# A change to a kernel

A Trainium2 kernel in raw Bass. Each change is traced through the code before it is run; then its result is given, and at the end why.

## The inputs

From the reference program:

~~~python
D_MODEL = 1024
BATCH = 1
SEQ = 512
DEPTH = 2
CHUNK = 64
Q_BLOCK = 128
RMS_EPS = 1e-6
ROPE_THETA = 500000.0
MLA_ROPE_THETA = 10000.0
MACARON_WEIGHT = 0.5
N_MOD = 9
D_FF = 2816
FOX_HEADS = 8
FOX_HD = 64
FOX_GATE_BIAS = 3.0
DSA_HEADS = 8
DSA_HD = 64
DSA_ROT = DSA_HD // 4
IDX_HEADS = 4
IDX_HD = 64
IDX_ROT = IDX_HD // 4
DSA_TOPK_MAX = 256
MLA_HEADS = 8
MLA_NOPE = 128
MLA_ROPE = 64
MLA_V = 128
MLA_Q_LORA = 384
MLA_KV_LORA = 256
MLA_DOWN = MLA_Q_LORA + MLA_KV_LORA + MLA_ROPE
HYB_SIZES = (FOX_HEADS * FOX_HD, FOX_HEADS * FOX_HD, FOX_HEADS * FOX_HD, FOX_HEADS,
             DSA_HEADS * DSA_HD, DSA_HEADS * DSA_HD, DSA_HEADS * DSA_HD,
             IDX_HEADS * IDX_HD, IDX_HEADS, IDX_HD)
HYB_IN = sum(HYB_SIZES)
HYB_OUT = FOX_HEADS * FOX_HD + DSA_HEADS * DSA_HD
N_EVEN = (DEPTH + 1) // 2
N_ODD = DEPTH // 2
D_FF_2 = 4 * D_MODEL
EPS = 1e-6
NEG_BIG = -1e30
M_HEADS = 4
M_DIM = D_MODEL // 16
M_WIDTH = M_HEADS * M_DIM
M_CONV = 4
M_CHUNK = 128
def setup_inputs(seed=0):
    out = dict(first_inputs(seed))
    for name, value in second_inputs(seed + 1).items():
        if name != "x":
            out[name + "_2"] = value
    return out
def setup_inputs(seed=0):
    import zlib
    import numpy as np
    out = dict(_drawn_inputs(seed))
    spreads = {}
    factors = {'norm_g': 5.083,
     'fox_b_f': 3.504,
     'mla_q_norm': 8.0,
     'mla_kv_norm': 8.0,
     'mlstm_norm_g_2': 8.0,
     'diff_q_norm_g_2': 7.515,
     'diff_k_norm_g_2': 7.57,
     'diff_subln_g_2': 4.37,
     'hgrn_lb_param_2': 3.283,
     'hgrn_norm_g_2': 8.0}
    for name, (base, spread) in spreads.items():
        noise = np.random.default_rng([zlib.crc32(name.encode()), seed]).standard_normal(out[name].shape)
        drawn = base * np.exp(spread * noise) if base else spread * noise
        out[name] = __import__('jax').numpy.asarray(drawn.astype(out[name].dtype))
    for name, factor in factors.items():
        out[name] = (out[name] * factor).astype(out[name].dtype)
    return out
~~~

## The kernel

This version passes the check below. Parts that the changes do not touch are left out, as marked.

~~~python
import math
from contextlib import ExitStack
import numpy as np
import concourse.bass as bass
from concourse import mybir
F32 = mybir.dt.float32
F32R = mybir.dt.float32r
I32 = mybir.dt.int32
U32 = mybir.dt.uint32
ALU = mybir.AluOpType
ACT = mybir.ActivationFunctionType
AX = mybir.AxisListType
P = 128
T = 512
NB = T // P
# ... lines 16 to 33 left out
DIFF_H = 4
# ... lines 35 to 52 left out
COFF2, NCONST2 = _offsets(CONSTS2)
# ... lines 54 to 77 left out
class Chain:
# ... lines 79 to 87 left out
    def __call__(self, ins):
        self.n += 1
        ins.then_inc(self.sem, 1)
        self.eng.wait_ge(self.sem, self.n if self.it is None else self.it * self.per + self.n)
# ... lines 92 to 95 left out
        self.cut = 0
# ... lines 97 to 100 left out
        self.wo = False
        self.seen = {}
    def got(self, name, n=1):
        self.seen[name] = self.seen.get(name, 0) + n
        self.eng.wait_ge(self.sems(name), self.seen[name])
# ... lines 106 to 129 left out
XQ, XK, XO, AQ, AK, HQ, HF, HG, GI, GF, XV, AV, HV, SP = 0, 2, 4, 6, 10, 14, 16, 18, 20, 21, 22, 24, 28, 30
def build(nc, x, small, consts, consts2, pos, adab, w, out):
    with ExitStack() as ctx:
        sems = {}
        def s(name):
            if name not in sems:
                sems[name] = ctx.enter_context(nc.semaphore(name))
            return sems[name]
        place = {}
# ... lines 139 to 147 left out
        big = sb("big", [P, 32, T])
        wk = sb("wk", [P, 6, T])
        tabs = sb("tabs", [P, 4, T])
        ring = sb("ring", [P, RING, SLAB])
        S = sb("S", [P, 2, T])
        E = sb("E", [P, 4, T])
        ET = sb("ET", [P, 2, T])
        ada_in = sb("ada_in", [P, 2, DC * 256])
# ... lines 156 to 174 left out
        Z = nc.alloc_sbuf_tensor_at("Z", [P, 4, T], F32, offset=place["rt"])
# ... lines 176 to 181 left out
        big_r = over("big_r", [P, 32, T], "big")
# ... lines 183 to 185 left out
        cst2 = ada_in[:, :, :].rearrange("p a b -> p (a b)")
        gate_raw = cst2[:, NCONST2:NCONST2 + 64 * DEPTH].rearrange("p (l f c j) -> p l f c j", l=DEPTH, f=2, j=4)
        gate_flat = cst2[:, NCONST2:NCONST2 + 64 * DEPTH].rearrange("p (l i) -> p l i", l=DEPTH)
        gate_w = nc.alloc_sbuf_tensor_at("gate_w", [P, DEPTH, GATE_W], F32R, offset=place["ada_in"] + 4 * (NCONST2 + P))
        def gate_weights(l, c):
            return gate_w[:, l, 4 * c:4 * c + P]
        LP = [ctx.enter_context(nc.psum_tensor(f"LP{i}", [P, 2, T], F32)) for i in range(2)]
        XBS = ctx.enter_context(nc.psum_tensor("XB", [P, 4, T], F32))
# ... lines 194 to 201 stand in the diff
            return selw[:, 21 - i:21 - i + rows]
        def halves_of(i):
            return sel40[0:40, i * P:(i + 1) * P]
        def qk_rows(i, r=slice(0, 40)):
            return big[r, 26 + i, :]
        def qk_parts(i, r=slice(0, 40)):
# ... lines 208 to 214 stand in the diff
        def memory_step(n):
            return n % 2, n // 2
        def gate_row(i):
            return big[0:4, (GI, GF)[i], :] if i < 2 else tmp[0:4, (i - 2) // 2, T * (i % 2):T * (i % 2) + T]
        def gate_rest(i):
            return big[32 * i:32 * i + 4, 27 + i, :]
        RQ, RKV = tabs[:, 0, :], tabs[:, 1, :]
        def latent_root(i, b=0, n=NB):
            return st[:, 16 + 4 * i + b:16 + 4 * i + b + n]
        def latent_high(c):
            return big_r[:, KN + c, :] if c < CKV else kv_high[:, c - CKV, :]
        def latent_squares(c):
            return Z[:, c, :] if c < 4 else tmpf[:, 1024:1536]
        AD = tmp[:, :, :].rearrange("p a (b t) -> p (a b) t", t=T)
        OD = [tabs[:, 0:3, :].rearrange("p a b -> p (a b)").rearrange("p (j t) -> p j t", j=2),
              wk[:, 0:3, :].rearrange("p a b -> p (a b)").rearrange("p (j t) -> p j t", j=2)]
        def cc(name, a=0, n=None):
            t, (o, wd) = (cst, COFF[name]) if name in COFF else (cst2, COFF2[name])
            return t[:, o + a:o + (wd if n is None else a + n)]
        rt4 = st[:, 54:58]
        R = tabs[:, 3, :]
        mean4, first4 = st[:, 0:4], st[:, 8:12]
        def square_home(c, late, second=False):
            if second:
                return tabs[:, 2 + c % 2, :] if c else rt[:, :]
# ... lines 240 to 244 left out
        def cum_tile(hh):
            return big[:, IQ + hh - 4, :] if hh >= 4 else (rt[:, :], rstd[:, :], tabs[:, 0, :], tabs[:, 1, :])[hh]
# ... lines 247 to 265 left out
        def blk(b):
            return slice(b * P, (b + 1) * P)
        def half(i):
            return slice(64 * (i % 2), 64 * (i % 2) + 64)
# ... lines 270 to 337 left out
        def first_ada(eng, a):
            if a < FIRST:
                eng.wait_ge(s(f"ada_first{a}"), 16)
            else:
                eng.wait_ge(s(f"ada_in{a % 2}"), 16)
# ... lines 343 to 345 left out
        def _(sp):
            pl = Place(sp, s)
            def load_ada(a, it):
# ... lines 349 to 354 left out
                sp.dma_start(ada_in[:, a % 2, :], src).then_inc(s(f"ada_in{a % 2}"), 16)
# ... lines 356 to 378 left out
            for name, n, width, _, _ in ORDER:
                n_ada = beside(pl, name)
                if name == consts2_at:
                    sp.wait_ge(s("ada_summed"), N_ADA)
                    sp.dma_start(cst2[:, 0:NCONST2], consts2).then_inc(s("const2_in"), 16)
# ... lines 384 to 408 left out
        def _(pe):
            pl = Place(pe, s)
            def mm(o, lhsT, rhs, start=True, stop=True):
                return pe.matmul(o, lhsT=lhsT, rhs=rhs, start=start, stop=stop)
# ... lines 413 to 496 left out
            def fill_heads(n, times):
                if times and pl.head + n // NB > 1:
                    pe.wait_ge(s("o_taken"), pl.head + n // NB - 1)
# ... lines 500 to 576 left out
            def diff_attention(l, score, val, beside):
                n_units = DIFF_H * NB
                u0, p0, h0 = 2 * l * n_units, pl.prob, pl.head
                for n in range(n_units + 3):
# ... lines 581 to 597 left out
                    if n >= 3:
                        i = n - 3
                        hh, qb = divmod(i, NB)
                        if qb == 0 and h0 + hh >= 2:
                            pe.wait_ge(s("o_taken"), h0 + hh - 1)
# ... lines 603 to 632 left out
            def index_products(first):
# ... lines 634 to 636 left out
                for n in range(first, first + 2):
# ... lines 638 to 640 left out
                    mm(idx_bank(n), big[half(i), IQ + i // 2, blk(qb)],
                       big[half(i), IK, 0:(qb + 1) * P]).then_inc(s("idx_done"), 1)
# ... lines 643 to 677 left out
            def duo_attention(pairs, scores, val, beside=None, wide=False):
                n_steps = pairs * NB
                for n in range(n_steps + 3):
# ... lines 681 to 696 left out
                    if n >= 3:
                        k, (g, qb) = pl.duo + n - 3, divmod(n - 3, NB)
                        if qb == 0 and wide:
                            pe.wait_ge(s("o_taken"), pl.head + 2 * g)
                        elif qb == 0 and pl.head + g >= 2:
                            pe.wait_ge(s("o_taken"), pl.head + g - 1)
# ... lines 703 to 728 left out
            pe.wait_ge(s("o_taken"), pl.head)
# ... lines 730 to 787 left out
            pe.wait_ge(s("o_taken"), pl.head)
# ... lines 789 to 792 left out
            for l in range(DEPTH):
# ... lines 794 to 899 left out
                def memory_scores(n):
                    cp, b = memory_step(n)
                    if n >= 2:
                        pe.wait_ge(s("ms_ready"), u0 + n - 1)
                    for j in range(2):
                        last = mm(LP[(n + 1) % 2][:, j, 0:T - b * P], big[half(j), XK + cp, blk(b)],
                                  big[half(j), XQ + cp, b * P:T])
                    last.then_inc(s("mqk_done"), 1)
                def spread_gate_rows(heads):
                    for i, hh in enumerate(heads):
                        last = mm(LP[1][:, i, :], cc("ident")[0:4, hh:hh + 1].to_broadcast([4, P]), gate_row(1))
                    last.then_inc(s("g_ready"), 1)
                def beside_maps(n):
# ... lines 913 to 919 left out
                    if n == 13:
                        pe.wait_ge(s("g_taken"), 2 * l + 2)
                        pl.got("em_rows")
                        for b in range(NB):
                            last = mm(LP[1][:, 0, 4 * b:4 * b + 4], gate_row(0)[:, blk(b)], cc("ident")[0:4, 0:4])
                        last.then_inc(s("em_cols"), 1)
                    if n == 16:
                        pe.wait_ge(s("em_taken"), l + 1)
                        pl.got("conv_silu", 4)
                        memory_scores(0)
# ... lines 930 to 933 left out
                diff_attention(l, diff_score, lambda hh, b: av[:, b, blk(hh)], beside_maps)
                def weighted(n):
                    cp, b = memory_step(n)
                    pe.wait_ge(s("ms_ready"), u0 + n + 1)
                    sn = (S, ET)[n % 2]
                    for j in range(2):
                        hh = 2 * cp + j
                        mm(XB[cp][half(j), b * P:T], xv[:, b, 64 * hh:64 * hh + 64], sn[:, j, 0:T - b * P],
                           start=b == 0, stop=b == NB - 1)
                    for j in range(2):
                        rows = slice(32 * (2 * cp + j), 32 * (2 * cp + j) + 32)
                        last = mm(XB[2][rows, b * P:T], cc("ones", 0, 32), sn[:, j, 0:T - b * P],
                                  start=b == 0, stop=b == NB - 1)
# ... lines 947 to 986 stand in the diff
                    slot, p = slab % RING, group % 2
                    high, rest = w_high(pl.cut + k, DC * 256), w_lo[:, slot, :]
                    if chunks[0] == 2:
                        pe.wait_ge(s(f"lin_taken{p}"), group // 2)
                        if BESIDE[pl.cut + k]:
                            pe.wait_ge(s("wo_cut"), wo_cuts(pl.cut + k))
                        else:
                            pe.wait_ge(s("w_cut"), normal_cuts(pl.cut + k))
                    for c in chunks:
                        u_high, u_rest = src(c)
                        for f in range(2):
                            o, cols = LP[p][:, f, :], slice(c * 256 + f * P, c * 256 + f * P + P)
                            mm(o, high[:, cols], u_high, start=c == 2, stop=False)
                            mm(o, rest[:, cols], u_high, start=False, stop=False)
# ... lines 1001 to 1007 stand in the diff
                last.then_inc(s("den_cols"), 1)
                out_products(0, range(5, DC))
                pl.got("num_squared")
                for b in range(NB):
                    for cp in range(2):
# ... lines 1013 to 1018 stand in the diff
                    for b in range(NB):
                        for j in range(2):
                            last = mm(XB[2 + cp][half(j), blk(b)], mem_col(cp, j, b).to_broadcast([P, 64]), cc("ident"))
                last.then_inc(s("num_spread"), 1)
                out_products(1, range(6, DC))
                out_products(0, range(2))
                out_products(1, range(2))
                for k in (2, 3):
                    out_products(k, (2, 3, 4, 5, 6, 7, 0, 1))
                pl.cut += WIDTH[f"wo{l}"][0]
                pl.slab += WIDTH[f"wo{l}"][0]
                pl.group += WIDTH[f"wo{l}"][0]
                pl.wo = True
# ... lines 1032 to 1036 left out
        def _(act):
            pl = Place(act, s)
            def f(o, i, fn, **kw):
                return act.activation(o, i, fn, **kw)
            def high(q, it=0):
# ... lines 1042 to 1046 left out
                f(used_part(q, w_high(q, width)), used_part(q, ring[:, slot, 0:width]), ACT.Copy).then_inc(s("w_high"), 1)
            def high_quarter(q, i):
# ... lines 1049 to 1051 left out
                f(quarter(w_high(q, width), i), quarter(ring[:, slot, :], i), ACT.Copy).then_inc(s("wo_high"), 1)
            def high_mixed(name, c, n=1):
                o = mixed_high(name, c)
                if n == 1:
                    f(o, u[:, c, :], ACT.Copy).then_inc(s("mix_high"), 1)
                else:
                    f(big_r[:, AV + c:AV + c + n, :], u[:, c:c + n, :], ACT.Copy).then_inc(s("mix_high"), n)
# ... lines 1059 to 1078 left out
            def high_input(dst, shift=None):
                for c in range(DC):
                    act.wait_ge(s("u_scaled"), pl.tu + c + 1)
                    if shift is None:
                        f(dst[:, c, :], u[:, c, :], ACT.Copy).then_inc(s("u_high"), 1)
# ... lines 1084 to 1087 left out
            def late_chunk(c, gains, twice):
                f(u_hi2[:, c, :], h[:, c, :], ACT.Copy, scale=gains[:, c:c + 1]).then_inc(s("u_high"), 1)
                if c >= 3:
                    act.wait_ge(s("sq_added"), pl.seen.get("sq_added", 0) + c - 2)
                f(square_home(c, True), h[:, c, :], ACT.Square).then_inc(s("h_squared"), 1)
                if twice:
                    if c >= 3:
                        act.wait_ge(s("second_added"), c - 2)
                    f(square_home(c, True, True), h[:, c, :], ACT.Square, scale=sp_("final_g", c)).then_inc(s("seconds"), 1)
# ... lines 1097 to 1104 left out
            def late_rms(gains, per=1, cut_at=(7,), twice=False):
# ... lines 1106 to 1118 left out
                f(rt4, XB[1][:, 0:NB], ACT.Sqrt, scale=1.0 / D, bias=cc("eps")).then_inc(s("rt_ready"), 1)
                pl.norm += 1
                if twice:
                    pl.got("second_mean")
                    f(mean4, mean4, ACT.Sqrt, bias=cc("eps")).then_inc(s("second_root"), 1)
            def hrms(per=1, cut_at=(7,)):
# ... lines 1125 to 1143 left out
                f(rt4, XB[1][:, 0:NB], ACT.Sqrt, scale=1.0 / D, bias=cc("eps")).then_inc(s("rt_ready"), 1)
# ... lines 1145 to 1166 left out
            def angles(k):
                for i in range(4) if k == DC - 1 else ():
                    pl.got("ang_ready")
                    f(tabs[:, i, :], big[:, ANGLES[i], :], ACT.Sin).then_inc(s("tab_ready"), 1)
            def diff_attention(l, beside):
                n_units = DIFF_H * NB
                u0, p0 = 2 * l * n_units, pl.prob
                for n in range(n_units + 2):
# ... lines 1175 to 1183 left out
                    if n >= 2:
# ... lines 1185 to 1188 left out
                        f(ET[:, i % 2, 0:W], XB[3][:, 0:W], ACT.Copy).then_inc(s("pt_done"), 1)
                    beside(n)
                pl.prob += n_units
            def duo_attention(pairs, beside=None, behind=None):
                n_steps = pairs * NB
                for n in range(n_steps + 2):
                    if n >= 2:
# ... lines 1196 to 1200 left out
                        f(pt[:, :, 0:W], LP[1][:, :, 0:W], ACT.Copy).then_inc(s("duo_pt"), 1)
# ... lines 1202 to 1222 left out
            def index_relus(first):
                for n in range(first, first + 2):
                    act.wait_ge(s("idx_done"), n + 1)
                    f(idx_bank(n), idx_bank(n), ACT.Relu, scale=0.125).then_inc(s("idx_relu"), 1)
            def hyb_take(k):
                g, c = pl.group + k, 2 * HYB_ORDER[k]
                act.wait_ge(s("lin_done"), pl.slab + k + 1)
                if c == IK:
# ... lines 1231 to 1236 left out
                    f(big[64:128, IK, :], o[0:64, :], ACT.Copy).then_inc(s(f"lin_taken{g % 2}"), 1)
# ... lines 1238 to 1240 left out
            def gates_and_index(k, it):
# ... lines 1242 to 1246 left out
                if k == 2:
                    pl.got("gate_abs")
                    f(hyb_row(2), hyb_row(2), ACT.Exp, scale=-1.0).then_inc(s("scalar_chain"), 1)
                    pl.got("scalar_chain")
                    f(gate_logs, hyb_row(2), ACT.Ln, bias=1.0).then_inc(s("gate_ln"), 1)
            def take_gates(first, banks):
                for i, bank in enumerate(banks):
                    act.wait_ge(s("cum_spread"), first + i + 1)
                    f(cum_tile(first + i), bank[:, :], ACT.Copy).then_inc(s("cum_taken"), 1)
# ... lines 1256 to 1280 left out
            def latent_square(k, it):
# ... lines 1282 to 1286 left out
                f(o, LP[(first + k) % 2][:, 0:n, :], ACT.Square).then_inc(s("latent_squared"), 1)
            def round_latents(k):
                act.wait_ge(s(f"lin_taken{(first + k) % 2}"), (first + k) // 2 + 1)
                for c in ((0, 1), (2, 3), (4,))[k]:
                    f(latent_high(c), big[:, c, :], ACT.Copy).then_inc(s("latent_high"), 1)
# ... lines 1292 to 1314 left out
            for l in range(DEPTH):
# ... lines 1316 to 1320 left out
                def squares_of(k, it):
                    k += 1
                    if 1 <= k < 5:
                        act.wait_ge(s("lin_done"), pl.slab + k)
                        c = 22 + 2 * ((k - 1) % 2)
                        f(big[:, c:c + 2, :], LP[(first + k) % 2][:, :, :], ACT.Square).then_inc(s("qk_squared"), 1)
                        c = AQ + 2 * k - 2
                        gains = sp_("qn", l) if k < 3 else key_gain(l)
                        f(big[:, c:c + 2, :], LP[(first + k) % 2][:, :, :], ACT.Copy, scale=gains)\
                            .then_inc(s(f"lin_taken{(first + k) % 2}"), 1)
                    if k == 1:
                        f(gate_rest(0), XB[2][64:68, :], ACT.Copy)
                        f(gate_rest(1), XB[2][96:100, :], ACT.Copy).then_inc(s("gates_moved"), 1)
# ... lines 1334 to 1346 left out
                def behind_slab(k):
                    if k == 2:
                        qk_root(0)
                    if k == 4:
                        pl.got("gate_abs")
                        f(gate_row(4), gate_row(4), ACT.Exp, scale=-1.0).then_inc(s("scalar_chain"), 1)
                        pl.got("scalar_chain")
                        f(gate_row(4), gate_row(4), ACT.Ln, bias=1.0).then_inc(s("gate_ln"), 1)
                        qk_root(1)
                    if k == 5:
                        slab_taken(k)
                        f(big[:, SP:SP + 2, :], big[:, HF:HF + 2, :], ACT.Sigmoid, scale=-1.0).then_inc(s("scalar_chain"), 1)
# ... lines 1359 to 1367 left out
                    if k == 7:
                        pl.got("em_log")
                        f(gate_row(0), gate_row(0), ACT.Exp, scale=-1.0).then_inc(s("em_rows"), 1)
# ... lines 1371 to 1386 left out
                def square_head(g, home):
                    act.wait_ge(s("o_taken"), o0 + g + 1)
                    f(home, u[:, 2 + g, :], ACT.Square).then_inc(s("mix_squared"), 1)
                def memory_exp(n):
# ... lines 1391 to 1394 left out
                    for j in range(2):
                        hh = 2 * cp + j
                        f(E[:, 2 * (n % 2) + j, 0:T - b * P], Z[:, hh, b * P:T], ACT.Exp,
                          bias=tokw[:, 4 * b + hh:4 * b + hh + 1]).then_inc(s("me_done"), 1)
                def beside_maps(n):
                    if n == 9:
                        pl.got("h_mix")
                        f(tabs[:, 0:2, :], u[:, 6:8, :], ACT.Square).then_inc(s("mix_squared"), 1)
                        square_head(0, wk[:, 0, :])
                    if n in (10, 12):
                        pl.got("g_ready")
                        f(Z[:, n - 10:n - 8, :], LP[1][:, :, :], ACT.Copy).then_inc(s("g_taken"), 1)
                    if n == 13:
                        square_head(1, wk[:, 1, :])
                    if n == 16:
                        square_head(2, wk[:, 2, :])
                        act.wait_ge(s("probs_done"), pl.prob + DIFF_H * NB - 1)
                        memory_exp(0)
                diff_attention(l, beside_maps)
                act.wait_ge(s("probs_done"), pl.prob)
                memory_exp(1)
                square_head(3, tabs[:, 2, :])
                high_quarter(pl.cut, 0)
# ... lines 1418 to 1438 stand in the diff
                high(pl.cut + 3)
                pl.got("mix_ready")
                high_mixed(f"wo{l}", 0, 2)
                pl.slab += WIDTH[f"wo{l}"][0]
                pl.group += WIDTH[f"wo{l}"][0]
                pl.cut += WIDTH[f"wo{l}"][0]
                late_rms(sp_("norm2", l * DC, DC), 2, (4, 6))
                for part in "ab":
                    g0 = pl.group
                    pl.low += 8
                    def square(k, it):
                        p = (g0 + k) % 2
                        act.wait_ge(s(f"lin_taken{p}"), at((g0 + k) // 2 + 1, it, RING // 2))
                        f(tmp[:, p, :], tmp[:, p, :], ACT.Square).then_inc(s("silu_done"), 1)
                    layer(f"up{l}{part}", square)
                    layer(f"down{l}{part}", last=part == "b")
        @block.gpsimd
        def _(gp):
            pl = Place(gp, s)
            def rest(q, it=0):
                slab, width = CUT_SLABS[q]
                gp.wait_ge(s("w_high"), at(normal_cuts(q), it, RING))
                gp.tensor_tensor(used_part(q, w_lo[:, slab % RING, 0:width]), used_part(q, ring[:, slab % RING, 0:width]),
                                 used_part(q, w_high(q, width)).bitcast(F32), ALU.subtract).then_inc(s("w_cut"), 1)
# ... lines 1463 to 1561 left out
            def rope(k, it):
# ... lines 1563 to 1565 left out
                for c in HYB_TURN[k] if k < len(HYB_TURN) else ():
# ... lines 1567 to 1569 left out
                    gp.tensor_tensor(big[:, 22 + r % 2, :], big[:, c, :], tabs[:, 1, :], ALU.mult).then_inc(s("rope_cos"), 1)
# ... lines 1571 to 1626 left out
        def _(dve):
            pl = Place(dve, s)
            link = Chain(dve, s("vector_chain"))
            tt, ts, stt = dve.tensor_tensor, dve.tensor_scalar, dve.scalar_tensor_tensor
            def ada_acc_(a, it, amid=None, slot=0):
# ... lines 1632 to 1634 left out
                else:
                    dve.wait_ge(s(f"ada_in{a % 2}"), at(16 * (a // 2 - FIRST // 2 + 1), it, 16 * RING // 2))
# ... lines 1637 to 1665 left out
            def take(name, body, before=None):
                n = WIDTH[name][0]
                n_ada = beside(pl, name)
                def one(k, it):
# ... lines 1670 to 1688 left out
            def root_total():
                dve.wait_ge(s("rt_ready"), pl.norm + 1)
                pl.norm += 1
                dve.reciprocal(root4(0, NB), rt4).then_inc(s("rstd_ready"), 1)
            def quarter_rest(q, i):
                slab, width = CUT_SLABS[q]
                pl.got("wo_high")
                ins = tt(quarter(w_lo[:, slab % RING, :], i), quarter(ring[:, slab % RING, :], i),
                         quarter(w_high(q, width), i).bitcast(F32), ALU.subtract)
                if i == 3:
                    ins.then_inc(s("wo_cut"), 1)
            def rest_mixed(name, c):
                pl.got("mix_high")
                tt(u_lo[:, c, :], u[:, c, :], mixed_high(name, c).bitcast(F32), ALU.subtract).then_inc(s("mix_cut"), 1)
# ... lines 1703 to 1734 left out
            def late_input(gains, twice=False):
# ... lines 1736 to 1743 left out
                if twice:
                    link(dve.reciprocal(first4, rt4))
                    link(tt(mean4, first4, first4, ALU.mult))
                    stt(mean4, XB[1][:, NB:2 * NB], 1.0 / D, mean4, ALU.mult, ALU.mult).then_inc(s("second_mean"), 1)
# ... lines 1748 to 1750 left out
                else:
                    dve.reciprocal(root4(0, NB), rt4).then_inc(s("rstd_ready"), 1)
# ... lines 1753 to 1768 left out
            def cut_hidden(k, it, p, first, per, product):
# ... lines 1770 to 1774 left out
                ts(big_r[:, dyn(big, k, it, per, per), :], o, 1.0, None, ALU.mult).then_inc(s("h_high"), 1)
            def hidden(k, it, p):
                dve.wait_ge(s("silu_done"), at(pl.silu + k + 1, it, RING))
                cut_hidden(k, it, p, pl.low, 1, lambda o:
                           tt(o, tmp[:, p, 0:T].unsqueeze(1), LP[p][:, 1:2, :], ALU.mult))
            def position_table(i):
# ... lines 1781 to 1789 left out
                for freq, quarter in ((("invf16", 0), ("invf16", 1), ("invf64", 0), ("invf64", 1))[i],):
# ... lines 1791 to 1794 left out
                    link(ts(x2, x2, MAGIC, None, ALU.subtract))
                    link(stt(x1, x2, -C1, x1, ALU.mult, ALU.add))
                    link(stt(x1, x2, -C2, x1, ALU.mult, ALU.add))
                    link(stt(x1, x2, -C3, x1, ALU.mult, ALU.add))
                    link(ts(x1, x1, math.pi / 2 * quarter, -3.1415925, ALU.add, ALU.max))
                    ts(o, x1, 3.1415925, None, ALU.min).then_inc(s("ang_ready"), 1)
                    dve.wait_ge(s("ang_ready"), i + 1)
            def second_block_constants():
                dve.wait_ge(s("const2_in"), 16 * (1 + 2 * DEPTH))
# ... lines 1804 to 1809 stand in the diff
                link(ts(seld, cc("blk64", 0, 46), 0.0, None, ALU.mult))
                for r in (0, 32):
                    link(dve.tensor_copy(seld[:, 6 + r:8 + r], selw[:, 6:8]))
                link(ts(sel40[0:40, :], cc("causal")[0:40, :], 0.0, None, ALU.mult))
                for r in (0, 32):
                    link(dve.tensor_copy(sel40[r:r + 8, :].rearrange("p (i t) -> p i t", t=64),
                                         cc("ident", r, 8)[r:r + 8, :].unsqueeze(2).to_broadcast([8, 8, 64])))
                link(ts(gate_w[:, :, 0:64], gate_flat, 1.0, None, ALU.mult))
                link(tt(gate_w[:, :, 64:128], gate_flat, gate_w[:, :, 0:64].bitcast(F32), ALU.subtract))
# ... lines 1819 to 1824 left out
                for l in range(DEPTH):
                    ins = tt(st[:, 18 + 2 * l:20 + 2 * l], lb[:, 2 * l:2 * l + 2], st[:, 16:18], ALU.subtract)
# ... lines 1827 to 1829 left out
                link(dve.reciprocal(st[:, 28:30], st[:, 26:28]))
                for l in range(DEPTH):
                    link(tt(st[:, 30 + 2 * l:32 + 2 * l], st[:, 22 + 2 * l:24 + 2 * l], st[:, 28:30], ALU.mult))
                link(tt(st[:, 34:36], st[:, 30:32], st[:, 30:32], ALU.subtract))
                link(tt(st[:, 36:38], st[:, 30:32], st[:, 32:34], ALU.add))
                link(tt(st[:, 36:38], st[:, 36:38], st[:, 30:32], ALU.subtract))
                link(ts(st[:, 38:42], st[:, 34:38], -1.0, 1.0, ALU.mult, ALU.add))
                for l in range(DEPTH):
                    for i in range(2):
                        a = l * 256 + 128 * i
                        link(dve.tensor_tensor_reduce(
                            out=rt[:, 0:64], in0=cc("lam", a, 64), in1=cc("lam", a + 64, 64), scale=1.0,
# ... lines 1842 to 1848 left out
            def ffn(l, j, up, down):
# ... lines 1850 to 1856 left out
                def add(k, it, p):
                    at_ = dyn(h, k, it, 1, 1)
                    o, g = h[:, at_, :], gate[:, at_]
                    stt(o, LP[p][:, 0:1, :], g, o, ALU.mult, ALU.add).then_inc(s(f"lin_taken{p}"), 1)
# ... lines 1861 to 1904 left out
            def diff_attention(l, dst, lam, beside):
                n_units = DIFF_H * NB
                u0, p0, h0 = 2 * l * n_units, pl.prob, pl.head
                def out_of(g):
                    dve.wait_ge(s("pv_done"), p0 + (g + 1) * NB)
                    dve.tensor_copy(u[:, dst + g, :], LP[0][:, (h0 + g) % 2, :]).then_inc(s("o_taken"), 1)
# ... lines 1911 to 1937 left out
            def duo_attention(pairs, bias, dst, beside=None, wide=False):
                n_steps = pairs * NB
                def out_of(g):
                    dve.wait_ge(s("pv_duo"), pl.duo + (g + 1) * NB)
                    for j in range(2) if wide else ():
                        dve.tensor_copy(u[:, dst + 2 * g + j, :], LP[0][:, j, :]).then_inc(s("o_taken"), 1)
                    if not wide:
                        dve.tensor_copy(u[:, dst + g, :], LP[0][:, (pl.head + g) % 2, :]).then_inc(s("o_taken"), 1)
# ... lines 1946 to 1987 left out
                link(dve.tensor_copy(row_of[r:r + 32, :], cc("ident", r, 8)[r:r + 32, :]))
            mod_in(0, 1)
            def gates_high():
# ... lines 1991 to 1994 left out
                stt(hyb_row(2), hyb_row(0), -1.0, hyb_row(0), ALU.mult, ALU.max).then_inc(s("gate_abs"), 1)
# ... lines 1996 to 2003 left out
            def index_sums(first):
                for n in range(first, first + 2):
# ... lines 2006 to 2010 left out
                    stt(sc, idx_bank(n), iwc, before, ALU.mult, ALU.add).then_inc(s("idx_used"), 1)
# ... lines 2012 to 2097 left out
            def latent_recip(i):
                pl.got("latent_root")
                dve.reciprocal(latent_root(i), latent_root(i)).then_inc(s("latent_recip"), 1)
# ... lines 2101 to 2104 left out
            def scaled(dst0, tile):
                def body(k, it, p):
                    tt(big[:, dst0 + 2 * k:dst0 + 2 * k + 2, :], LP[p][:, :, :],
                       tile.unsqueeze(1).to_broadcast([P, 2, T]), ALU.mult).then_inc(s(f"lin_taken{p}"), 1)
# ... lines 2109 to 2125 left out
            def values_taken(k, it, p):
                tt(mv[k], LPF[p].rearrange("p (t c) -> p t c", c=256),
                   latent_root(1).unsqueeze(2).to_broadcast([P, NB, 256]), ALU.mult).then_inc(s(f"lin_taken{p}"), 1)
# ... lines 2129 to 2144 left out
            for l in range(DEPTH):
# ... lines 2146 to 2156 left out
                def gates_begin():
                    link(ts(gate_row(3), gate_row(1), sp_("gateb", 2 * l + 1)[r4, :], None, ALU.add))
                    link(ts(gate_row(2), gate_row(3), 0.0, None, ALU.min))
                    stt(gate_row(4), gate_row(3), -1.0, gate_row(3), ALU.mult, ALU.max).then_inc(s("gate_abs"), 1)
# ... lines 2161 to 2171 left out
                def turn_qk(k):
                    g = pl.group - 1 + k
                    dve.wait_ge(s(f"lin_taken{g % 2}"), g // 2 + 1)
                    for i in range(2):
# ... lines 2176 to 2180 left out
                        tt(big[:, c, :], sines, Z[:, r % 2, :], ALU.add).then_inc(s("rope_done"), 1)
# ... lines 2182 to 2216 left out
                def exponents(step):
# ... lines 2218 to 2222 left out
                    tt(X[:, :, 1, :], Bv[:, :, 1, :], ref, ALU.subtract).then_inc(s("x_ready"), 1)
# ... lines 2224 to 2318 left out
                def gate_diagonal(n):
# ... lines 2320 to 2322 left out
                    g = Z[:, 2 * cp:2 * cp + 2, blk(b)]
                    tt(g, g, cc("tri").unsqueeze(1).to_broadcast([P, 2, P]), ALU.add).then_inc(s("g_diag"), 1)
                def memory_weights(n):
# ... lines 2326 to 2328 left out
                    if n >= 2:
                        dve.wait_ge(s("m_out"), u0 + n - 1)
                    stt((S, ET)[n % 2][:, :, 0:W], LP[(n + 1) % 2][:, :, 0:W], 0.125, E[:, 2 * (n % 2):2 * (n % 2) + 2, 0:W],
# ... lines 2332 to 2339 left out
                        dve.tensor_copy(em_cols, LP[1][:, 0, 0:16]).then_inc(s("em_taken"), 1)
                    if n == 17:
                        memory_weights(0)
                diff_attention(l, 2, st[:, 50 + l:51 + l], beside_maps)
                link(ts(st[:, 52:53], sp_("subln", l), 1.0 - init, None, ALU.mult))
                pl.got("h_g")
                pl.got("o_sigmoid")
# ... lines 2347 to 2374 stand in the diff
                link(tt(mem_cols, mem_cols, den, ALU.max))
                link(stt(mem_cols, mem_cols, RMS_EPS, mem_cols, ALU.mult, ALU.mult))
                pl.got("num_summed")
                stt(mem_cols, XB[3][:, 0:16], 1.0 / P, mem_cols, ALU.mult, ALU.add).then_inc(s("num_rows"), 1)
                pl.got("num_squared")
                link(stt(u[:, 0:2, :], XBS[:, 0:2, :], sp_("mnorm", l), big[:, XO:XO + 2, :], ALU.mult, ALU.mult))
                pl.got("num_root")
                dve.reciprocal(mem_cols, mem_cols).then_inc(s("num_recip"), 1)
                pl.got("num_spread")
                tt(u[:, 0:2, :], u[:, 0:2, :], XBS[:, 2:4, :], ALU.mult).then_inc(s("mix_ready"), 1)
                pl.got("mix_high", 2)
                tt(u_lo[:, 0:2, :], u[:, 0:2, :], big_r[:, AV:AV + 2, :].bitcast(F32), ALU.subtract)\
# ... lines 2387 to 2390 left out
                take(f"wo{l}", add2, lambda k: squares_before(k, True))
                pl.wo = True
                late_input(sp_("norm2", l * DC, DC))
                def square(k, it, p):
# ... lines 2395 to 2397 left out
                    stt(o, LP[p][:, :, :], 0.0, over_two(R), ALU.max, ALU.mult).then_inc(s(f"lin_taken{p}"), 1)
                    dve.wait_ge(s("silu_done"), at(pl.silu + k + 1, it, RING))
                    ts(big_r[:, dyn(big, k, it, 2, 2), :], o, 1.0, None, ALU.mult).then_inc(s("h_high"), 1)
# ... lines 2401 to 2403 left out
                for part in "ab":
                    take(f"up{l}{part}", square)
# ... lines 2406 to 2409 left out
def _const_table(lam):
# ... lines 2411 to 2421 left out
    for name, half in (("rot16", 8), ("rot64", 32)):
# ... lines 2423 to 2441 left out
    for name, rot, theta in (("invf16", 16, 500000.0), ("invf64", 64, 10000.0)):
        half = rot // 2
# ... lines 2444 to 2449 left out
    half = 8
# ... lines 2451 to 2459 left out
    for cp in range(2):
        for half in range(2):
# ... lines 2462 to 2467 left out
    K, F = wt.shape
    return np.ascontiguousarray(wt.reshape(K // P, P, F // 256, 256).transpose(2, 1, 0, 3)).reshape(F // 256, P, -1)
def _down(wt):
    K = wt.shape[0]
# ... lines 2472 to 2527 left out
        for i, part in enumerate("ab"):
# ... lines 2529 to 2549 left out
    got = r.results[0]["out"]
    return np.ascontiguousarray(got.transpose(1, 0, 2).reshape(D, T).T)[None]
~~~

## The check

Each version is built for the chip and then run in the instruction-level simulator with its race detector on. The run must end, and the outputs must be finite and agree with the reference within bounds. A version can fail by a data race, a semaphore race, a deadlock, NaN or inf, wrong values, a read of memory that it has not written, or a refusal by the build. The simulator fills memory that was never written with NaN and refuses most reads of bytes that still belong to an earlier tile.

## Change 1, to the kernel above

~~~diff
--- before.py
+++ after.py
@@ -194,8 +194,14 @@
         XB = [XBS[:, i, :] for i in range(4)]
         LPF = [t[:, :, :].rearrange("p a b -> p (a b)") for t in LP]
         sel40 = nc.alloc_sbuf_tensor_at("sel40", [P, T], F32R, offset=place["ada_in"] + 4 * (NCONST2 + T))
+        ones_at = nc.alloc_sbuf_tensor_at("ones_at", [P, P], F32R, offset=place["ada_in"] + 4 * (NCONST2 + 2 * T + 120))
         selw = cst2[:, NCONST2 + 2 * T:NCONST2 + 2 * T + 32]
         seld = cst2[:, NCONST2 + 2 * T + 32:NCONST2 + 2 * T + 78]
+        selh = cst2[:, NCONST2 + 2 * T + 78:NCONST2 + 2 * T + 114]
+        def strip(b):
+            return slice(32 * b, 32 * b + 32)
+        def head_sums(i):
+            return selh[:, 3 - i:35 - i] if i < DIFF_H else half_sums(i - 2, 32)
         def half_sums(i, rows):
             return seld[:, 6 - 2 * i:6 - 2 * i + rows]
         def full_sums(i, rows):
@@ -208,7 +214,11 @@
             return big_r[r, 29 - i, :]
         def mix_col(i, b=None, n=1):
             return ada_acc[:, 0:32] if b is None else ada_acc[:, 8 * b + i:8 * b + i + n]
+        mix_roots, mix_whole = big[:, GI, 0:P], big[:, GI, P:2 * P]
+        mix_parts = big_r[:, GF, 0:P], big_r[:, GF, P:2 * P]
         em_cols, mem_cols = ada_acc[:, 32:48], ada_acc[:, 48:64]
+        def mix_bank(i):
+            return LP[0][:, 0, :] if i == 5 else XB[3][:, :]
         def mem_col(cp, j, b):
             o = 4 * b + 2 * cp + j
             return mem_cols[:, o:o + 1]
@@ -947,40 +957,41 @@
                     last.then_inc(s("m_out"), 1)
                 def mix_sum(i, square):
                     for b in range(NB):
-                        o = 8 * b + i
-                        if i < DIFF_H:
-                            last = mm(XB[3][:, o:o + 1], square[:, blk(b)], cc("ones", 0, 1))
-                        else:
-                            last = mm(XB[3][:, o:o + 2], square[:, blk(b)], selw[:, 6:8])
+                        last = mm(XB[3][strip(b), 0:P], head_sums(i), square[:, blk(b)], start=i == 4, stop=i == 3)
                     return last
                 def mix_spread(i):
                     if i == 0:
                         pl.got("mix_recip")
-                    else:
+                    elif i < 5:
                         pe.wait_ge(s("mix_scaled"), 6 * l + i)
-                    for b in range(NB):
-                        if i < DIFF_H:
-                            last = mm(XB[3][:, blk(b)], mix_col(i, b).to_broadcast([P, P]), cc("ident"))
-                        for j in range(2) if i >= DIFF_H else ():
-                            last = mm(XB[3][half(j), blk(b)], mix_col(2 * i - 4 + j, b).to_broadcast([P, 64]), cc("ident"))
+                    for part in mix_parts:
+                        for b in range(NB):
+                            r = 32 * b + (i if i < DIFF_H else 2 * i - 4)
+                            if i < DIFF_H:
+                                one = ones_at[:, r:r + 1].to_broadcast([P, P])
+                            else:
+                                one = ones_at[:, r:r + 2].unsqueeze(2).to_broadcast([P, 2, 64])
+                            last = mm(mix_bank(i)[:, blk(b)], one, part, start=part is mix_parts[0],
+                                      stop=part is mix_parts[1])
                     last.then_inc(s("mix_spread"), 1)
+                weighted(0)
+                pe.wait_ge(s("o_taken"), pl.head)
+                memory_scores(1)
                 pl.got("mix_squared", 4)
                 for cp in range(2):
-                    mix_sum(4 + 2 * cp, tabs[:, cp, :])
+                    mix_sum(4 + cp, tabs[:, cp, :])
                 for hh in range(3):
                     mix_sum(hh, wk[:, hh, :])
-                pe.wait_ge(s("o_taken"), pl.head)
-                memory_scores(1)
-                weighted(0)
+                memory_scores(2)
+                weighted(1)
                 pl.got("mix_squared")
                 mix_sum(3, tabs[:, 2, :]).then_inc(s("mix_summed"), 1)
-                for n in range(2, 2 * NB + 1):
+                for n in range(3, 2 * NB + 1):
                     if n < 2 * NB:
                         memory_scores(n)
                     weighted(n - 1)
-                    if n >= 4:
-                        mix_spread(n - 4)
-                mix_spread(5)
+                    if n >= 5:
+                        mix_spread(n - 5)
                 src = mixed(f"wo{l}")
                 def out_products(k, chunks):
                     slab, group = pl.slab + k, pl.group + k
@@ -1001,7 +1012,10 @@
                             last = mm(o, high[:, cols], u_rest, start=False, stop=c == 1)
                     if chunks[-1] == 1:
                         last.then_inc(s("lin_done"), 1)
-                out_products(0, range(2, 5))
+                out_products(0, range(2, 4))
+                mix_spread(4)
+                mix_spread(5)
+                out_products(0, range(4, 5))
                 pl.got("den_copied")
                 for b in range(NB):
                     last = pe.transpose(XB[2][:, blk(b)], E[:, 0, blk(b)], cc("ident"))
@@ -1013,6 +1027,7 @@
                         o = 4 * b + 2 * cp
                         last = mm(XB[3][:, o:o + 2], Z[:, cp, blk(b)], selw[:, 6:8])
                 last.then_inc(s("num_summed"), 1)
+                pe.wait_ge(s("mix_scaled"), 6 * (l + 1))
                 out_products(1, range(2, 6))
                 pl.got("num_recip")
                 for cp in range(2):
@@ -1418,21 +1433,22 @@
                 for n in range(2, 2 * NB):
                     memory_exp(n)
                     high_quarter(pl.cut + (n - 1) // 4, (n - 1) % 4)
-                    if n == 2:
+                    if n == 3:
                         pl.got("mix_summed")
-                        f(mix_col(0), XB[3][:, 0:32], ACT.Sqrt, scale=1.0 / P, bias=cc("eps")).then_inc(s("mix_root"), 1)
-                    if n >= 5:
-                        act.wait_ge(s("mix_scaled"), 6 * l + n - 4)
-                        high_mixed(f"wo{l}", n - 3)
+                        f(mix_roots, XB[3][:, 0:P], ACT.Sqrt, scale=1.0 / P, bias=cc("eps")).then_inc(s("mix_root"), 1)
+                    if n >= 6:
+                        act.wait_ge(s("mix_scaled"), 6 * l + n - 5)
+                        high_mixed(f"wo{l}", n - 4)
                 high_quarter(pl.cut + 1, 3)
-                act.wait_ge(s("mix_scaled"), 6 * l + 4)
-                high_mixed(f"wo{l}", 5)
+                for c in (4, 5):
+                    act.wait_ge(s("mix_scaled"), 6 * l + c - 1)
+                    high_mixed(f"wo{l}", c)
+                act.wait_ge(s("m_out"), (l + 1) * 2 * NB)
+                f(E[:, 0, :], XB[2][:, :], ACT.Copy).then_inc(s("den_copied"), 1)
+                f(Z[:, 0:2, :], XBS[:, 0:2, :], ACT.Square).then_inc(s("num_squared"), 1)
                 for i in (4, 5):
                     pl.got("h_gated")
                     high_mixed(f"wo{l}", 2 + i)
-                act.wait_ge(s("m_out"), (l + 1) * 2 * NB)
-                f(E[:, 0, :], XB[2][:, :], ACT.Copy).then_inc(s("den_copied"), 1)
-                f(Z[:, 0:2, :], XBS[:, 0:2, :], ACT.Square).then_inc(s("num_squared"), 1)
                 high(pl.cut + 2)
                 pl.got("num_rows")
                 f(mem_cols, mem_cols, ACT.Sqrt).then_inc(s("num_root"), 1)
@@ -1804,6 +1820,9 @@
                 tt(gain[:, :], sp_("final_g", 0, DC), sp_("norm1", 0, DC), ALU.mult).then_inc(s("gain_ready"), 1)
                 link(ts(cc("causal"), cc("causal"), -1.0, None, ALU.mult))
                 link(ts(selw, cc("blk64", 0, 32), 0.0, None, ALU.mult))
+                link(ts(selh, cc("blk64", 0, 36), 0.0, None, ALU.mult))
+                link(dve.tensor_copy(selh[:, 3:4], cc("ones", 0, 1)))
+                link(dve.tensor_copy(ones_at, cc("ident")))
                 link(ts(selw[:, 6:7], cc("blk64", 0, 1), 2.0, None, ALU.mult))
                 link(ts(selw[:, 7:8], cc("blk64", 64, 1), 2.0, None, ALU.mult))
                 link(dve.tensor_copy(selw[:, 21:22], cc("ones", 0, 1)))
@@ -2347,28 +2366,37 @@
                 def mix_scale(i):
                     pl.got("mix_spread")
                     gains = st[:, 52:53] if i < DIFF_H else sp_("hnorm", l)
-                    stt(u[:, 2 + i, :], u[:, 2 + i, :], gains, XB[3][:, :], ALU.mult, ALU.mult)\
+                    stt(u[:, 2 + i, :], u[:, 2 + i, :], gains, mix_bank(i), ALU.mult, ALU.mult)\
                         .then_inc(s("mix_scaled"), 1)
                     if i >= DIFF_H:
                         dve.wait_ge(s("mix_scaled"), 6 * l + i + 1)
                         cp = i - DIFF_H
                         tt(u[:, 6 + cp, :], u[:, 6 + cp, :], big[:, HG + cp, :], ALU.mult).then_inc(s("h_gated"), 1)
+                def mix_factors():
+                    pl.got("mix_root")
+                    link(dve.reciprocal(mix_whole, mix_roots))
+                    link(ts(mix_parts[0], mix_whole, 1.0, None, ALU.mult))
+                    tt(mix_parts[1], mix_whole, mix_parts[0].bitcast(F32), ALU.subtract).then_inc(s("mix_recip"), 1)
                 for n in range(1, 2 * NB + 1):
                     if n < 2 * NB - 1:
                         gate_diagonal(n + 1)
                     if n < 2 * NB:
                         memory_weights(n)
-                    quarter_rest(pl.cut + (n - 1) // 4, (n - 1) % 4)
-                    if n == 3:
-                        pl.got("mix_root")
-                        dve.reciprocal(mix_col(0), mix_col(0)).then_inc(s("mix_recip"), 1)
-                    if n >= 4:
-                        mix_scale(n - 4)
-                    if n >= 6:
-                        rest_mixed(f"wo{l}", n - 4)
-                mix_scale(5)
+                    if n <= 4:
+                        quarter_rest(pl.cut, n - 1)
+                    if n == 4:
+                        mix_factors()
+                    if n >= 5:
+                        mix_scale(n - 5)
+                    if n >= 7:
+                        rest_mixed(f"wo{l}", n - 5)
+                rest_mixed(f"wo{l}", 4)
+                for i in (4, 5):
+                    mix_scale(i)
                 for c in (5, 6, 7):
                     rest_mixed(f"wo{l}", c)
+                for i in range(4):
+                    quarter_rest(pl.cut + 1, i)
                 dve.wait_ge(s("den_cols"), l + 1)
                 den = XB[2][:, 0:T:32]
                 link(stt(mem_cols, den, -1.0, em_cols, ALU.mult, ALU.max))
~~~

### Trace

1. The hunks, in order.
   - Helpers: `ones_at` (F32R, 128 columns at NCONST2+1144), `selh` (36 columns at NCONST2+1102), `strip`, `head_sums`; `mix_roots`/`mix_whole` in `big` row GI=20, `mix_parts` in row GF=21; `mix_bank(i)`, which is XB[3], or LP[0] bank 0 for i=5.
   - PE: `mix_sum` writes rows of XB[3] strips; `mix_spread` does two passes over `mix_parts`; `weighted(0)` moves ahead of the `o_taken` wait; the spreads move one trip later, 4 and 5 into the gap of `out_products(0)`; a `mix_scaled` wait is added before `out_products(1)`.
   - ACT: the root moves to n==3, `high_mixed` moves one trip later, and `den_copied` and `num_squared` come earlier.
   - DVE constants: fills of `selh` and `ones_at`.
   - DVE mixing: `mix_factors`, later scales, and the second slab's quarter rests at the end.

2. Constants. `selh` is columns 1102..1138 past NCONST2. `seld` ends at 1102 and `ones_at` starts at 1144, so there is no overlap. `selh` is zeroed, then column 3 is set to ones. `head_sums(0)` is columns 3:35, with the one at local 0; `head_sums(3)` is 0:32, with the one at local 3. For i=4, `half_sums(2, 32)` is seld[2:34]: columns 6,7 land at 4,5, and columns 38,39 stay outside. For i=5, seld[0:32] puts them at 6,7. `ones_at` gets the identity. All fills are linked. The `CONSTS2` table, from which NCONST2 is computed, is in lines left out, so the total is not formed.

3. Sums. Does `start=i == 4` wipe another block's sum? Calls come as 4, 5, 0, 1, 2, then 3. Block b writes partitions 32b..32b+31 of XB[3], one quadrant each. The Trainium skill's PSUM page says that a first matmul clears bits over the bank times the quadrants written, so each b owns its own bits. The four starts do not meet, and i=5,0,1,2,3 accumulate. The intervening `memory_scores(2)` and `weighted(1)` write LP[1], XB[0] and XB[2], not XB[3]. Rows 8..31 of each strip receive zeros, so the root there is sqrt(eps) and the reciprocal is finite. Every partition of XB[3][:, 0:P] is written before `f(mix_roots, XB[3][:, 0:P], ACT.Sqrt, ...)`.

4. `weighted(0)` ahead of `o_taken`. It waits for `ms_ready` u0+1, reads S and writes XB[0] and XB[2]. The `o_taken` wait protects LP[0], which `memory_scores(1)` writes, LP[(1+1)%2], and that call still follows the wait. DVE makes the first weights at n==17, which needs nothing after this point on PE. No cycle appears there.

5. Counts on the root. ACT posts `mix_squared` four times by n=16 (the two at n=9, then 13, 16) and a fifth after `memory_exp(1)`; PE takes 4 and then 1. `mix_summed` follows `weighted(1)`, which needs `memory_weights(1)` on DVE, which needs ACT's `memory_exp(1)`. ACT waits for `mix_summed` only at n==3, and DVE for `mix_root` at its n==4, after the third `wo_high`-dependent rest and `memory_weights(4)`. Whether `memory_exp(4)` sits after the root on ACT matters: it does, but ACT's root needs only `weighted(1)`, so it proceeds and DVE n=4 follows.

6. Rows 20 and 21 of `big`. They held `gate_row(0)` and `gate_row(1)`. PE reads them last at n==13 and in the gate spreads, before `mix_summed` on the same engine, where matmuls complete in order. ACT writes row 20 after that signal, and DVE writes row 21 after `mix_root`. Where `w_high` stores the quarters is in left-out lines.

7. The spread, by hand for i=0. `for part in mix_parts:` is the outer loop and `for b in range(NB):` the inner. The output is `mix_bank(i)[:, blk(b)]`, XB[3] columns 0:128, 128:256, 256:384, 384:512, all 128 partitions. T=512 fp32 is 2048 bytes, one whole bank. Selection is right: column r=32b+i of the identity picks row r of the part. For i=4 the pair 32b+4, 32b+5 fills 64 partitions each.

8. Which flags reach those eight matmuls? Pass one, high part: b=0 start=True, b=1 start=True, b=2 start=True, b=3 start=True. Pass two, rest: b=0..3 start=False, stop=True. The PSUM page states that a start clears the written-bits of the whole 2 KiB bank over the quadrants written, and leaves the data. Here every output covers all four quadrants. After b=0 the bits of 0:128 are set; b=1's start clears them and sets 128:256; b=2 clears again; b=3 leaves bits only on 384:512.

9. Pass two then meets those bits. At b=0 the bit is clear, so the rest overwrites the high part instead of adding to it; b=1 and b=2 likewise. At b=3 the bit is set and the sum high+rest is right. Does anything close this, such as a distinct bank per b? `mix_bank(i)` gives one bank for every b. Does `stop` change bits? The same page says it has no effect.

10. Size of the error. `mix_parts[1]` is `mix_whole` minus its F32R rounding, a small residue of the factor. For tokens 0..383, `mix_scale(i)` multiplies `u[:, 2 + i, :]` by that residue rather than by 1/rms. Six of the eight mixed chunks are therefore almost zero for three blocks of four, in both layers and for i=0..5. Values stay finite.

11. LP[0] for i=5. `out_products(0, range(2, 4))` opens a group in LP[group % 2]. If that were LP[0], `mix_spread(5)` would overwrite it. The parity of `pl.group` comes from left-out lines; the added `mix_scaled` wait before `out_products(1)` fits slab 0 on LP[1] and slab 1 on LP[0]. `memory_scores(7)` also used LP[0], and `weighted(7)` waited for its reader.

12. Later order. ACT rounds chunks 2,3 at n=6,7, then 4,5, then 6,7. DVE rests take 2,3 at n=7,8, then 4, then 5,6,7 after the scales, so the `mix_high` counts match. `mix_scale(4)` needs PE's spread 4, which follows products of chunks 2,3; their rests and the first slab's cut come earlier on DVE. ACT's c=5 waits for 6l+4, given by `mix_scale(3)` at n=8. `den_copied` waits only for `m_out`. The second slab's rests follow and feed `out_products(1)`. No cycle.

13. Weighing. Sums, counts and waits hold on the printed lines; the unseen placements are only possible faults. The written-bit loss in `mix_spread` happens on every schedule, since PE's own order fixes it, and on the chip it raises no error. The forecast is finite but wrong outputs.

Verdict before the run: it gives wrong values (chance of passing: 4 in 100).

### Result

The version was refused by the build.

~~~text
AssertionError: matmul: the stationary operand (lhsT) lowers to [[128, 128], [1, 2], [0, 64]], which must be a [K, M] pattern with exactly one free dimension (got 3 dims including the partition dim); slice or rearrange lhsT so its free dims merge (the compiler back end: "RHS AP can only have one free dimension")
  line 418, in build: @block.tensor
  line 1016, in _: mix_spread(4)
  line 974, in mix_spread: last = mm(mix_bank(i)[:, blk(b)], one, part, start=part is mix_parts[0],
  line 422, in mm: return pe.matmul(o, lhsT=lhsT, rhs=rhs, start=start, stop=stop)
~~~

## Trying a fix

The build refuses the stationary operand of `mix_spread(4)`: partition pair `[128, 128]`, then `[1, 2]` and `[0, 64]`. These come from `ones_at[:, r:r + 2].unsqueeze(2).to_broadcast([P, 2, 64])`, whose steps 1 and 0 cannot merge. Step 7 checked only its selection. A repair needs one free dimension per stationary operand: a 64-wide broadcast column of `cc("ident")` for each `half(j)`, against fp32 `mix_whole`, in the form the old kernel built. The F32R pair stays for heads 0 to 3, since a half-height F32R output is unproved here. Steps 8 and 9 found a second fault: with a start for each block in one bank, the part loop must run inside the block loop. Further, `tensor_copy(ones_at, ...)` hands over a bare tensor, where other printed uses slice; the vector block is not reached yet.

~~~diff
--- before.py
+++ after.py
@@ -965,13 +965,12 @@
                     elif i < 5:
                         pe.wait_ge(s("mix_scaled"), 6 * l + i)
-                    for part in mix_parts:
-                        for b in range(NB):
-                            r = 32 * b + (i if i < DIFF_H else 2 * i - 4)
-                            if i < DIFF_H:
-                                one = ones_at[:, r:r + 1].to_broadcast([P, P])
-                            else:
-                                one = ones_at[:, r:r + 2].unsqueeze(2).to_broadcast([P, 2, 64])
-                            last = mm(mix_bank(i)[:, blk(b)], one, part, start=part is mix_parts[0],
-                                      stop=part is mix_parts[1])
+                    for b in range(NB):
+                        r = 32 * b + (i if i < DIFF_H else 2 * i - 4)
+                        for k, part in enumerate(mix_parts) if i < DIFF_H else ():
+                            last = mm(mix_bank(i)[:, blk(b)], ones_at[:, r:r + 1].to_broadcast([P, P]), part,
+                                      start=k == 0, stop=k == 1)
+                        for j in range(2) if i >= DIFF_H else ():
+                            last = mm(mix_bank(i)[half(j), blk(b)],
+                                      cc("ident")[:, r + j:r + j + 1].to_broadcast([P, 64]), mix_whole)
                     last.then_inc(s("mix_spread"), 1)
                 weighted(0)
@@ -1823,5 +1822,5 @@
                 link(ts(selh, cc("blk64", 0, 36), 0.0, None, ALU.mult))
                 link(dve.tensor_copy(selh[:, 3:4], cc("ones", 0, 1)))
-                link(dve.tensor_copy(ones_at, cc("ident")))
+                link(dve.tensor_copy(ones_at[:, :], cc("ident")))
                 link(ts(selw[:, 6:7], cc("blk64", 0, 1), 2.0, None, ALU.mult))
                 link(ts(selw[:, 7:8], cc("blk64", 64, 1), 2.0, None, ALU.mult))
~~~

Every stationary operand now has one free dimension. Each block's high and rest products are adjacent, so the next block's start clears only the bits of a finished sum. `mix_whole` is complete before `mix_recip`, which PE takes before any spread. The risks left are the blocks not yet built, the placement of rows 20 and 21 beside the rounded weights, and the likely parity that keeps `mix_spread(5)` off the open group. A pass is more likely than not. Chance of passing: 76 in 100.

The patched version passed the check.

The pass confirms that the build accepts the new operands and that the outputs agree; the patched version was not run on a chip. It cures the refused shape and gives up the high-and-rest F32R pair for spreads 4 and 5. "The form the old kernel built" holds for the shape: there `mix_col` was stationary and `cc("ident")` moving. The loop swap and the `ones_at[:, :]` slice were not tested alone. The forecast guessed the group parity and the placement of rows 20 and 21, which left-out lines fix.

## Why change 1 failed

The rule comes from the message: a stationary operand is a [K, M] pattern with exactly one free dimension. The calls for i=0 to 3 meet it, because `ones_at[:, r:r + 1].to_broadcast([P, P])` repeats a single column. Before the change, the last two chunks were protected by one matmul per `j`, with `mix_col(2 * i - 4 + j, b).to_broadcast([P, 64])`. The patch makes the operand legal and does not merely silence the check.

On a chip. The build refuses this version, so no program exists and nothing reaches a chip.

The trace in hindsight. Step 7 went wrong. It says "For i=4 the pair 32b+4, 32b+5 fills 64 partitions each", which checks what the operand selects and assumes that the matmul may take it. Step 13 therefore forecasts finite but wrong outputs, where the build refuses the version before any output exists.

Steps 8 and 9 describe a second fault, hidden by the refusal and not run. The patched version lacks it: `b` is now outside `part`, and the last two chunks use one pass.

Step 2 passes over one more line. It says "`ones_at` gets the identity", but the fill hands the bare tensor `ones_at` to `tensor_copy`, where the patched version writes `ones_at[:, :]`. The build stopped in the PE block before it traced that line, so the runs do not show whether the bare tensor would also have been refused.

Two slips change no verdict. Step 3 says that `weighted(1)` writes XB[0]; `memory_step(1)` gives cp=1, so it writes XB[1] and XB[2]. Step 5 puts the root's use after the third rest; at n=4 it is the fourth.

To carry over. When a change gives a matmul a new stationary operand, write it out as [step, count] pairs, merge the free dimensions that can merge, and check that exactly one is left before following its values.
